# A change to a kernel

A Trainium2 kernel in Tile for eight cores. Each change is traced through the code before it is run; then its result is given, and at the end why.

## The inputs

From the reference program:

~~~python
D_MODEL = 1024
BATCH = 1
SEQ = 1024
DEPTH = 1
CHUNK = 64
EPS = 1e-6
D_MIX = D_MODEL
SB_HEADS = 8
SB_HEAD_DIM = 64
SB_WIDTH = SB_HEADS * SB_HEAD_DIM
SB_QBLOCK = 128
GDN_HEADS = 4
GDN_HEAD_DIM = 128
GDN_WIDTH = GDN_HEADS * GDN_HEAD_DIM
CONV_WIDTH = 4
SB_QKV_COLS = 3 * SB_WIDTH
GDN_QKV_COLS = 3 * GDN_WIDTH
GDN_GATE_COLS = GDN_WIDTH
IN_COLS = SB_QKV_COLS + GDN_QKV_COLS + GDN_GATE_COLS + 2 * GDN_HEADS
PEER_HEADS = 8
N_KEYS = 128
N_EXPERTS = N_KEYS * N_KEYS
PEER_TOPK = 16
PEER_QDIM = 256
PEER_HALF = PEER_QDIM // 2
PEER_TOKEN_BLOCK = 128
kernel_name = "hybrid_sbattn_gdn_peer_layer"
_drawn_inputs = setup_float32
def setup_float32(seed: int = 0) -> dict:
    key = jax.random.key(0)
    ks = jax.random.split(key, 18)
    f32 = jnp.float32
    nrm = lambda k, shape, sc: jax.random.normal(k, shape, f32) * sc
    dt = jnp.exp(jax.random.uniform(ks[8], (DEPTH, GDN_HEADS), f32, np.log(1e-3), np.log(1e-1)))
    return {
        "x": jax.random.normal(ks[0], (BATCH, SEQ, D_MODEL), f32),
        "norm1_w": 1.0 + nrm(ks[1], (DEPTH, D_MODEL), 0.02),
        "w_in": nrm(ks[2], (DEPTH, D_MODEL, IN_COLS), D_MODEL ** -0.5),
        "sb_q_norm_w": 1.0 + nrm(ks[3], (DEPTH, SB_HEAD_DIM), 0.02),
        "sb_k_norm_w": 1.0 + nrm(ks[4], (DEPTH, SB_HEAD_DIM), 0.02),
        "sb_out_norm_w": 1.0 + nrm(ks[5], (DEPTH, SB_WIDTH), 0.02),
        "gdn_conv_w": nrm(ks[6], (DEPTH, CONV_WIDTH, GDN_QKV_COLS), CONV_WIDTH ** -0.5),
        "gdn_a_log": jnp.log(jax.random.uniform(ks[7], (DEPTH, GDN_HEADS), f32, 1.0, 16.0)),
        "gdn_dt_bias": dt + jnp.log(-jnp.expm1(-dt)),
        "gdn_out_norm_w": 1.0 + nrm(ks[9], (DEPTH, GDN_HEAD_DIM), 0.02),
        "w_out": nrm(ks[10], (DEPTH, D_MIX, D_MODEL), D_MIX ** -0.5),
        "norm2_w": 1.0 + nrm(ks[11], (DEPTH, D_MODEL), 0.02),
        "peer_w_q": nrm(ks[12], (DEPTH, D_MODEL, PEER_HEADS * PEER_QDIM), D_MODEL ** -0.5),
        "peer_sub_keys_1": nrm(ks[13], (DEPTH, PEER_HEADS, N_KEYS, PEER_HALF), PEER_HALF ** -0.5),
        "peer_sub_keys_2": nrm(ks[14], (DEPTH, PEER_HEADS, N_KEYS, PEER_HALF), PEER_HALF ** -0.5),
        "peer_u": nrm(ks[15], (DEPTH, N_EXPERTS, D_MODEL), D_MODEL ** -0.5),
        "peer_v": nrm(ks[16], (DEPTH, N_EXPERTS, D_MODEL), PEER_TOPK ** -0.5),
    }
def setup_float32(seed=0):
    import zlib
    import numpy as np
    out = dict(_drawn_inputs(seed))
    spreads = {}
    factors = {'sb_q_norm_w': 5.4,
     'sb_k_norm_w': 6.286,
     'sb_out_norm_w': 10.346,
     'gdn_out_norm_w': 15.937,
     'norm2_w': 13.164}
    for name, (base, spread) in spreads.items():
        noise = np.random.default_rng([zlib.crc32(name.encode()), seed]).standard_normal(out[name].shape)
        drawn = base * np.exp(spread * noise) if base else spread * noise
        out[name] = __import__('jax').numpy.asarray(drawn.astype(out[name].dtype))
    for name, factor in factors.items():
        out[name] = (out[name] * factor).astype(out[name].dtype)
    return out
def setup_inputs():
    return {k: jnp.asarray(v).astype(jnp.bfloat16) for k, v in setup_float32(0).items()}
~~~

## The kernel

This version passes the check below. Parts that the changes do not touch are left out, as marked.

~~~python
from contextlib import ExitStack
import ml_dtypes
import numpy as np
import concourse.bass as bass
from concourse import mybir
from concourse.kernels.custom_comms.mesh import (
    tile_mesh_allgather_device,
    tile_mesh_alltoall_device,
    tile_mesh_reducescatter_device,
)
F32 = mybir.dt.float32
F16 = mybir.dt.float16
BF = mybir.dt.bfloat16
U32 = mybir.dt.uint32
AF = mybir.ActivationFunctionType
ALU = mybir.AluOpType
AX = mybir.AxisListType
EPS = 1e-6
GROUPS = [list(range(8))]
DBG = None
def input_shard_spec():
    all8 = ("core_a", "core_b", "hbm")
    return {
        "peer_u": (None, all8, None),
        "peer_v": (None, all8, None),
        "gdn_a_log": (None, ("core_a", "core_b")),
        "gdn_dt_bias": (None, ("core_a", "core_b")),
    }
def _consts():
    i = np.arange(128)
    p, f = i[:, None], i[None, :]
    c16 = [np.eye(128)]
# ... lines 33 to 55 stand in the diff
def bc_last(ap, n):
    return ap.unsqueeze(2).to_broadcast([ap.shape[0], ap.shape[1], n])
def kernel(tc, ins, outs):
    nc = tc.nc
    PE, ACT, DVE, POOL, SP = nc.tensor, nc.scalar, nc.vector, nc.gpsimd, nc.sync
    out = outs[0][0]
    pid = nc.partition_id()
    x = ins["x"][0]
    w_in = ins["w_in"][0]
    PS = bass.MemoryType.PSUM
    es = ExitStack()
    base = es.enter_context(tc.tile_pool(name="base", bufs=1))
    c16n, cbfn, c32n = _consts()
    c16 = base.tile([128, c16n.shape[1]], F16, name="c16")
    cbf = base.tile([128, cbfn.shape[1]], BF, name="cbf")
# ... lines 71 to 80 stand in the diff
    DVE.memset(lnq[:], float(np.log(128.0**-0.5)))
    one = base.tile([128, 1], F32, name="one")
    DVE.memset(one[:], 1.0)
    mhalf = base.tile([128, 16], F32, name="mhalf")
    DVE.memset(mhalf[:], -0.5)
    wfull = base.tile([128, 8, 128], F32, name="wfull")
    xown = base.tile([128, 1024], BF, name="xown")
    osend = base.tile([128, 8, 128], F32, name="osend")
    n2w = base.tile([128, 1024], BF, name="n2w")
    pid2 = pid // 2
    wv = w_in.rearrange("(k p) c -> p k c", p=128)
    right0 = ExitStack()
    UTp = right0.enter_context(tc.tile_pool(name="utp", bufs=1, side="right", reuse_waits="tile"))
    UT = UTp.tile([128, 8, 2048], BF, name="UT")
    right = ExitStack()
    A = right.enter_context(tc.tile_pool(name="ra", bufs=1, side="right"))
    pa = ExitStack()
    G = pa.enter_context(tc.tile_pool(name="g", bufs=1))
    US = pa.enter_context(tc.tile_pool(name="us", bufs=4))
    W16 = A.tile([128, 8, 520], F16, name="W16")
    wraw = W16[:].bitcast(BF)
    wg16 = A.tile([128, 8, 512], F16, name="wg16")
    wgraw = wg16[:].bitcast(BF)
# ... lines 104 to 140 stand in the diff
    PO = ps1.enter_context(tc.tile_pool(name="po", bufs=1, space=PS))
    def pjt(*shape):
        t = PJ.tile([128, 512], F32, name="pj")
        if len(shape) == 2:
            return t[:, 0 : shape[0] * shape[1]].rearrange("p (a b) -> p a b", a=shape[0])
        return t[:, 0 : shape[0]] if shape else t[:]
    ss1 = base.tile([128, 1], F32, name="ss1")
    rs1 = base.tile([128, 1], F32, name="rs1")
    xn = A.tile([128, 1024], F16, name="xn")
    hTo = A.tile([128, 8, 128], F16, name="hTo")
    hA = A.tile([128, 8, 8, 128], F16, name="hA")
    man = ExitStack()
    man.enter_context(tc.manual_schedule(engines={mybir.EngineType.Activation}))
    ACT.activation(osend[:].rearrange("p a b -> p (a b)"), xown[:], AF.Square, scale=1.0 / 32, accum_out=ss1[:])
    POOL.tensor_scalar(rs1[:], ss1[:], EPS, None, op0=ALU.add)
    POOL.tensor_tensor(rs1[:], rs1[:], mhalf[:, 0:1], op=ALU.pow)
    DVE.tensor_scalar(xn[:], xown[:], rs1[:, 0:1], None, op0=ALU.mult)
    pt = PT.tile([128, 8, 128], F16, name="pt")
    for k in range(8):
        PE.transpose(pt[:, k, :], xn[:, k * 128 : (k + 1) * 128], id16)
    DVE.tensor_copy(hTo[:], pt[:])
    tile_mesh_allgather_device(
        tc,
        hA[:].rearrange("p r k t -> p r (k t)"),
        hTo[:].rearrange("p k t -> p (k t)"),
# ... lines 166 to 176 stand in the diff
        for k in range(8):
            PE.transpose(ptu[:, k, :], ur[:, k * 128 : k * 128 + 128], idbf)
# ... lines 179 to 226 stand in the diff
        pj = pjt(4, 128)
        for b in range(4):
            for k in range(8):
                PE.matmul(pj[:, b, 0:72], hA[:, hf * 4 + b, k, :], W16[:, k, 448:520], start=k == 0, stop=k == 7)
        DVE.tensor_copy(ab[:, hf * 4 : hf * 4 + 4, :], pj[:, :, 64:72])
        DVE.tensor_copy(vnat[:, hf * 4 : hf * 4 + 4, :], pj[:, :, 0:64])
    W4 = pa.enter_context(tc.tile_pool(name="w4", bufs=1))
    g = G.tile([128, 8], F32, name="gg")
    beta = G.tile([128, 8], F32, name="beta")
    ya = G.tile([128, 8], F32, name="ya")
    t1 = G.tile([128, 8], F32, name="t1")
    t2 = G.tile([128, 8], F32, name="t2")
    nA = G.tile([128, 1], F32, name="nA")
    bcol = G.tile([128, 8], F32, name="bcol")
    ACT.preload_act_table_set("natural_log_exp_and_others")
    ACT.activation(nA[:], adtf[:, 0:1], AF.Exp)
    DVE.tensor_scalar(ya[:].unsqueeze(2), ab[:, :, bass.ds(pid2, 1)], adtf[:, 1:2], None, op0=ALU.add)
    DVE.tensor_copy(bcol[:].unsqueeze(2), ab[:, :, bass.ds(pid2 + 4, 1)])
    ACT.activation(t1[:], ya[:], AF.Abs)
    ACT.activation(t1[:], t1[:], AF.Exp, scale=-1.0)
    ACT.activation(t1[:], t1[:], AF.Ln, bias=one[:])
    DVE.tensor_scalar(t2[:], ya[:], 0.0, None, op0=ALU.max)
    DVE.tensor_tensor(t1[:], t1[:], t2[:], op=ALU.add)
    DVE.tensor_scalar(g[:], t1[:], nA[:, 0:1], -1.0, op0=ALU.mult, op1=ALU.mult)
    ACT.activation(bcol[:], bcol[:], AF.Exp, scale=-1.0)
    DVE.tensor_scalar(bcol[:], bcol[:], 1.0, None, op0=ALU.add)
    DVE.reciprocal(beta[:], bcol[:])
    GT = W4.tile([128, 8, 128], F32, name="GT", tag="gt")
    DVE.tensor_tensor(GT[:], bc_mid(tri32, 8), bc_last(g[:], 128), op=ALU.mult)
# ... lines 256 to 262 stand in the diff
    PE.matmul(pgc, tri32, g[:], start=True, stop=True)
    DVE.tensor_copy(Gc[:], pgc)
    expG = G.tile([128, 8], F32, name="expG")
    egl = G.tile([128, 8], F32, name="egl")
    eGL = G.tile([128, 8], F32, name="eGL")
    ACT.activation(expG[:], Gc[:], AF.Exp)
    ACT.activation(egl[:], Gbc[:, :, 127], AF.Exp)
    DVE.tensor_tensor(eGL[:], Gbc[:, :, 127], Gc[:], op=ALU.subtract)
    ACT.activation(eGL[:], eGL[:], AF.Exp)
    d1 = W4.tile([128, 8, 128], F32, name="d1", tag="gt")
# ... lines 273 to 280 stand in the diff
    POOL.tensor_tensor(E[:], E[:], bc_last(beta[:], 128), op=ALU.mult)
    def proj(c0, c1, hf):
        m = c1 - c0
        pj = pjt()
        for k in range(8):
            PE.matmul(pj[0:m, :], W16[:, k, c0:c1], hA[:, hf * 4 : hf * 4 + 4, k, :], start=k == 0, stop=k == 7)
# ... lines 287 to 350 stand in the diff
        h4 = slice(hf * 4, hf * 4 + 4)
        pkk = pjt(4, 128)
        for c in range(4):
            cs = slice((hf * 4 + c) * 128, (hf * 4 + c) * 128 + 128)
            PE.matmul(pkk[:, c, :], gq[:, 1, cs], gq[:, 1, cs], start=True, stop=True)
        DVE.tensor_tensor(AA[:, h4, :], pkk[:], E[:, h4, :], op=ALU.mult)
        pkq = pjt(4, 128)
        for c in range(4):
            cs = slice((hf * 4 + c) * 128, (hf * 4 + c) * 128 + 128)
            PE.matmul(pkq[:, c, :], gq[:, 1, cs], gq[:, 0, cs], start=True, stop=True)
        DVE.tensor_tensor(iT[:, h4, :], pkq[:], ET[:, h4, :], op=ALU.mult)
    rw = G.tile([128, 8, 192], F16, name="rw")
    kd = G.tile([128, 8, 128], F16, name="kd")
    bg = G.tile([128, 8], F32, name="bg")
    DVE.tensor_tensor(bg[:], beta[:], expG[:], op=ALU.mult)
    ptk = PT.tile([128, 8, 128], F16, name="pt")
    for c in range(8):
        PE.transpose(ptk[:, c, :], gq[:, 1, c * 128 : c * 128 + 128], id16)
    DVE.tensor_tensor(rw[:, :, 64:192], ptk[:], bc_last(bg[:], 128), op=ALU.mult)
    DVE.tensor_tensor(kd[:], ptk[:], bc_last(eGL[:], 128), op=ALU.mult)
    ptv = PT.tile([128, 8, 64], F16, name="pt")
    for c in range(8):
        PE.transpose(ptv[:, c, :], vs[:, c * 128 : c * 128 + 128], id16[0:64, 0:64])
    DVE.tensor_tensor(rw[:, :, 0:64], ptv[:], bc_last(beta[:], 64), op=ALU.mult)
    SB = pa.enter_context(tc.tile_pool(name="sb", bufs=2))
    def sb_a(i):
        L = 128 * (i + 1)
        s = SB.tile([128, 1025], F32, name="s")
        POOL.memset(s[:, L : L + 1], 1.0)
        for c0 in range(0, L, 512):
            n = min(512, L - c0)
            pz = pjt()
            PE.matmul(pz[:, 0:n], qT[:, 0, i * 128 : i * 128 + 128], qT[:, 1, c0 : c0 + n], start=True, stop=True)
            ACT.activation(s[:, c0 : c0 + n], pz[:, 0:n], AF.Sigmoid, scale=-0.125)
# ... lines 385 to 391 stand in the diff
        ptw = PT.tile([128, 8, 128], F16, name="pt")
        for kb in range(i + 1):
            PE.transpose(ptw[:, kb, :], w[:, kb * 128 : kb * 128 + 128], id16)
        wT = SB.tile([128, 8, 128], F16, name="wT")
        DVE.tensor_copy(wT[:, 0 : i + 1, :], ptw[:, 0 : i + 1, :])
        po = pjt()
        for kb in range(i + 1):
            PE.matmul(po[:, 0:64], wT[:, kb, :], vnat[:, kb, :], start=kb == 0, stop=kb == i)
        DVE.tensor_copy(osend[:, i, 0:64], po[:, 0:64])
    TU = pa.enter_context(tc.tile_pool(name="tu", bufs=2))
# ... lines 402 to 408 stand in the diff
            def uu(c):
                return id16 if l == 0 else Um[hf][:, c, :]
            def tt_(c):
                return id16 if l == 0 else Tm[hf][:, c, :]
            p1 = pjt(4, 128)
            for c in range(4):
                PE.matmul(p1[:, c, :], AA[:, hf * 4 + c, :], uu(c), start=True, stop=True)
            P1 = TU.tile([128, 4, 128], F16, name=f"P1{hf}")
            DVE.tensor_tensor(P1[:], p1, bc_mid(lmask[l], 4), op=ALU.mult)
            pu = pjt(4, 128)
            for c in range(4):
                PE.matmul(pu[:, c, :], id16, uu(c), start=True, stop=False)
                PE.matmul(pu[:, c, :], tt_(c), P1[:, c, :], start=False, stop=True)
            nU = TU.tile([128, 4, 128], F16, name=f"nU{hf}")
            ACT.copy(nU[:], pu)
            if l < 6:
                pt_ = pjt(4, 128)
                for c in range(4):
                    PE.matmul(pt_[:, c, :], P1[:, c, :], tt_(c), start=True, stop=True)
                nT = TU.tile([128, 4, 128], F16, name=f"nT{hf}")
                DVE.tensor_tensor(nT[:], pt_, bc_mid(id16, 4) if l == 0 else Tm[hf][:], op=ALU.add)
                Tm[hf] = nT
# ... lines 431 to 440 stand in the diff
        for c in range(2):
            cc = c2 * 2 + c
            PE.matmul(pw[:, c, :], Um[cc // 4][:, cc % 4, :], rw[:, cc, :], start=True, stop=True)
        ACT.copy(uw[:, c2 * 2 : c2 * 2 + 2, :], pw)
    MT = G.tile([128, 8, 128], F16, name="MT")
    RT = G.tile([128, 8, 128], F16, name="RT")
    for hf in range(2):
        pm = pjt(4, 128)
# ... lines 449 to 457 stand in the diff
            PE.matmul(pr[:, c, :], uw[:, cc, 64:192], iT[:, cc, :], start=True, stop=True)
        DVE.tensor_tensor(RT[:, hf * 4 : hf * 4 + 4, :], qdT[:, hf * 4 : hf * 4 + 4, :], pr[:], op=ALU.subtract)
    S16 = G.tile([128, 8, 64], F16, name="S16")
    pS = PO.tile([128, 8, 64], F32, name="pS")
    for c in range(7):
        PE.matmul(pS[:, c, :], kd[:, c, :], uw[:, c, 0:64], start=c == 0, stop=False, skip_group_check=True)
    for c in range(7):
        if c > 0:
            PE.matmul(pS[:, c, :], MT[:, c, :], S16[:, c - 1, :], start=False, stop=c == 6, skip_group_check=True)
        DVE.tensor_copy(S16[:, c, :], pS[:, c, :])
    pgo = pjt(8, 64)
    for c in range(8):
        PE.matmul(pgo[:, c, :], iT[:, c, :], uw[:, c, 0:64], start=True, stop=c == 0)
# ... lines 471 to 477 stand in the diff
    wqp = right.enter_context(tc.tile_pool(name="wqp", bufs=1, side="right", reuse_waits="tile"))
    wq = wqp.tile([128, 8, 2048], BF, name="wq")
    keysT = wqp.tile([128, 16, 128], BF, name="keysT")
    wout = wqp.tile([128, 8, 1024], BF, name="wout")
    wov = ins["w_out"][0]
    wqv = ins["peer_w_q"][0].rearrange("(k p) c -> p k c", p=128)
    SP.dma_start(out=wout[0:64, :, :], in_=wov[0:512, :].rearrange("(r p) d -> p r d", p=64))
    SP.dma_start(out=wout[64:128, :, :], in_=wov[512:1024, :].rearrange("(r p) d -> p r d", p=64))
    for k in range(0, 8, 2):
        SP.dma_start(out=wq[:, k : k + 2, :], in_=wqv[:, k : k + 2, :])
    for hh, nm in enumerate(["peer_sub_keys_1", "peer_sub_keys_2"]):
        kr = US.tile([128, 8, 128], BF, name="kraw", tag="ur")
        SP.dma_start(out=kr[:], in_=ins[nm][0].rearrange("h k d -> k h d"))
        ptu = PT.tile([128, 8, 128], BF, name="pt")
# ... lines 492 to 498 stand in the diff
    POOL.tensor_scalar(nss[:], nss[:], 1.0 / 64, EPS, op0=ALU.mult, op1=ALU.add)
# ... lines 500 to 515 stand in the diff
    P3 = ps3.enter_context(tc.tile_pool(name="p3", bufs=2, space=PS))
    P3c = ps3.enter_context(tc.tile_pool(name="p3c", bufs=2, space=PS))
    P3b = ps3.enter_context(tc.tile_pool(name="p3b", bufs=1, space=PS))
    msq = DP.tile([128, 8, 64], F32, name="msq")
    mss = DP.tile([128, 8], F32, name="mss")
    gss = DP.tile([128, 8], F32, name="gss")
    mix = DP.tile([128, 8, 128], F16, name="mix")
    DVE.tensor_tensor(msq[:], mixr[:, :, 64:128], mixr[:, :, 64:128], op=ALU.mult)
    DVE.tensor_reduce(mss[:], msq[:], axis=AX.X, op=ALU.add)
    DVE.tensor_tensor(
        gss[:].rearrange("p (a b) -> p a b", b=2),
        mss[:, 0::2].unsqueeze(2).to_broadcast([128, 4, 2]),
        mss[:, 1::2].unsqueeze(2).to_broadcast([128, 4, 2]),
        op=ALU.add,
    )
    POOL.tensor_scalar(gss[:], gss[:], 1.0 / 128, EPS, op0=ALU.mult, op1=ALU.add)
    POOL.tensor_tensor(gss[:], gss[:], mhalf[:, 0:8], op=ALU.pow)
# ... lines 533 to 559 left out
    tile_mesh_allgather_device(
# ... lines 561 to 564 left out
        replica_groups=GROUPS,
# ... lines 566 to 571 left out
    for hf in range(2):
# ... lines 573 to 578 left out
    for c4 in range(4):
        pq = P3.tile([128, 4, 128], F32, name="px")
        for c in range(4):
            cc = c4 * 4 + c
# ... lines 583 to 585 left out
    pscs = []
    for c4 in range(4):
        psc = P3c.tile([128, 4, 128], F32, name="psc")
        for c in range(4):
            PE.matmul(psc[:, c, :], qq[:, c4 * 4 + c, :], keysT[:, c4 * 4 + c, :], start=True, stop=True)
        pscs.append(psc)
    v16 = DP.tile([128, 16, 16], F32, name="v16")
    i16 = DP.tile([128, 16, 16], U32, name="i16")
    TK = D.enter_context(tc.tile_pool(name="tk", bufs=2))
    for hh in range(16):
        rep = TK.tile([128, 128], F32, name="rep")
        DVE.max(v16[:, hh, 0:8], pscs[hh // 4][:, hh % 4, :])
        DVE.match_replace(rep[:], v16[:, hh, 0:8], pscs[hh // 4][:, hh % 4, :], -3e38)
        DVE.max(v16[:, hh, 8:16], rep[:])
        DVE.max_index(i16[:, hh, 0:8], v16[:, hh, 0:8], pscs[hh // 4][:, hh % 4, :])
        DVE.max_index(i16[:, hh, 8:16], v16[:, hh, 8:16], rep[:])
# ... lines 602 to 649 stand in the diff
    DVE.tensor_copy(geT[:], pge[:])
    D.close()
    ps3.close()
    right.close()
    R2 = right0.enter_context(tc.tile_pool(name="r2", bufs=1, side="right", reuse_waits="tile"))
    V = R2.tile([128, 16, 1024], BF, name="V")
    vv = ins["peer_v"][0].rearrange("(e p) d -> p e d", p=128)
    for e in range(0, 16, 4):
        SP.dma_start(out=V[:, e : e + 4, :], in_=vv[:, e : e + 4, :])
    Gs = [R2.tile([128, 8, 16, 64], BF, name="Gs0")]
    Gr = [None, None]
    F = es.enter_context(tc.tile_pool(name="f", bufs=2, reuse_waits="tile"))
    PGG = es.enter_context(tc.tile_pool(name="pgb", bufs=2, space=PS))
# ... lines 663 to 681 stand in the diff
            Gs[0][:].rearrange("q s k t -> q s (k t)"),
            replica_groups=GROUPS,
        )
        for e in range(16):
            pu = PU.tile([128, 8, 64], F32, name="pu")
            for k in range(8):
                PE.matmul(
                    pu[:], UT[:, k, e * 128 : e * 128 + 128], hnA[:, :, k, p * 64 : p * 64 + 64], start=k == 0, stop=k == 7
                )
            ACT.activation(act[:, e, p], pu[:], AF.Gelu_apprx_tanh)
        for e in range(16):
            DVE.tensor_tensor(act[:, e, p], act[:, e, p], Gr[p][:, :, e, :], op=ALU.mult)
    for p in range(2):
        for m2 in range(2):
            part = F.tile([128, 2, 1024], BF, name="part")
            for mi in range(2):
# ... lines 698 to 713 left out
            tile_mesh_reducescatter_device(
# ... lines 715 to 718 left out
                replica_groups=GROUPS,
# ... lines 720 to 732 left out
~~~

## The check

Each version is built for the chip and then run in the instruction-level simulator with its race detector on. The run must end, and the outputs must be finite and agree with the reference within bounds. A version can fail by a data race, a semaphore race, a deadlock, NaN or inf, wrong values, a read of memory that it has not written, or a refusal by the build. The simulator fills memory that was never written with NaN and refuses most reads of bytes that still belong to an earlier tile. Tile gives a tile its slot at its first write; tiles of one tag take their slots in the order in which the code first writes them, while other ready work may be reordered; a deadlock over slots is found when the kernel is built. The race detector takes semaphore waits and drains, with what follows from them, as order. Queue order serves between TensorE's matmuls and transposes, except in the row-tile case below; on another engine it does not order a compute instruction's write after an earlier compute instruction's read, whatever the distance. It also counts as data races, when nothing orders them, two engines on one PSUM bank and 32-partition quadrant, reads included; two matmuls from different row tiles of one tiling mode into one bank and quadrant; and two Pool instructions in which different Q7 cores both read or both write the same 16 partitions, the cores being counted from each operand's start partition. A wait on an engine's compute instruction covers its earlier compute instructions. Most reads of SBUF or PSUM bytes last written under another tensor's name are refused, padding included.

## Change 1, to the kernel above

~~~diff
--- before.py
+++ after.py
@@ -33,23 +33,10 @@
     for l in range(7):
         up = ((f >> l) == (p >> l) + 1) & ((f >> (l + 1)) == (p >> (l + 1)))
         c16.append(-up.astype(np.float32))
-    m = np.zeros((128, 1024))
-    m[:, 896:] = f >= p
-    c16.append(m)
+    c16.append(f >= p)
     c16 = np.concatenate(c16, axis=1).astype(np.float16)
-    cbf = np.concatenate([np.eye(128), np.ones((128, 128)), np.broadcast_to(f, (128, 128))], axis=1)
-    cbf = cbf.astype(ml_dtypes.bfloat16)
-    c32 = np.concatenate(
-        [
-            np.eye(128),
-            np.ones((128, 128)),
-            (p <= f).astype(np.float32),
-            np.where(f < p, 0.0, -1e30),
-            np.where(f >= p, 0.0, -1e30),
-            np.broadcast_to(np.arange(16)[None, :], (128, 16)),
-        ],
-        axis=1,
-    ).astype(np.float32)
+    cbf = np.concatenate([np.eye(128), np.broadcast_to(f, (128, 128))], axis=1).astype(ml_dtypes.bfloat16)
+    c32 = np.concatenate([np.eye(128), (p <= f).astype(np.float32)], axis=1).astype(np.float32)
     return c16, cbf, c32
 def bc_mid(ap, n):
     return ap.unsqueeze(1).to_broadcast([ap.shape[0], n, ap.shape[1]])
@@ -71,10 +58,20 @@
     c32 = base.tile([128, c32n.shape[1]], F32, name="c32")
     id16 = c16[:, 0:128]
     lmask = [c16[:, 128 + 128 * l : 256 + 128 * l] for l in range(7)]
-    sbmask = c16[:, 1024:2048]
-    idbf, onesbf, iotabf = cbf[:, 0:128], cbf[:, 128:256], cbf[:, 256:384]
-    id32, ones32, tri32 = c32[:, 0:128], c32[:, 128:256], c32[:, 256:384]
-    negl, negu, iota16 = c32[:, 384:512], c32[:, 512:640], c32[:, 640:656]
+    sbmask = base.tile([128, 1024], F16, name="sbmask")
+    POOL.memset(sbmask[:, 0:896], 0.0)
+    idbf, iotabf = cbf[:, 0:128], cbf[:, 128:256]
+    id32, tri32 = c32[:, 0:128], c32[:, 128:256]
+    ones32 = base.tile([128, 128], F32, name="ones32")
+    POOL.memset(ones32[:], 1.0)
+    onesbf = base.tile([128, 128], BF, name="onesbf")
+    POOL.memset(onesbf[:], 1.0)
+    bdones = base.tile([128, 128], BF, name="bdones")
+    POOL.memset(bdones[:], 0.0)
+    POOL.memset(bdones[0:64, 0:64], 1.0)
+    POOL.memset(bdones[64:128, 64:128], 1.0)
+    negl = base.tile([128, 128], F32, name="negl")
+    negu = base.tile([128, 128], F32, name="negu")
     epst = base.tile([128, 1], F32, name="epst")
     DVE.memset(epst[:], EPS)
     lnq = base.tile([128, 1], F32, name="lnq")
@@ -104,37 +101,44 @@
     n1 = base.tile([128, 8], F32, name="n1")
     n1b = base.tile([128, 8], BF, name="n1b")
     adt = base.tile([128, 2], BF, name="adt")
-    sbqk = base.tile([64, 2], BF, name="sbqk")
+    sbqk = base.tile([128, 1], BF, name="sbqk")
     convw = base.tile([128, 3, 4], BF, name="convw")
     gow = base.tile([128, 128], BF, name="gow")
     sbow = A.tile([128, 512], BF, name="sbow")
     SP.dma_start(out=xown[:], in_=x[bass.ds(pid * 128, 128), :])
-    ACT.dma_start(out=c16[:], in_=nc.inline_tensor(c16n, name="c16n")[:, :])
-    ACT.dma_start(out=n1b[:], in_=ins["norm1_w"][0].rearrange("(k p) -> p k", p=128))
-    ACT.dma_start(out=cbf[:], in_=nc.inline_tensor(cbfn, name="cbfn")[:, :])
-    SP.dma_start(out=wraw[:, :, 512:520], in_=wv[:, :, 3584:3592])
+    SP.dma_start(out=c16[:, 0:128], in_=nc.inline_tensor(c16n[:, 0:128], name="c16a")[:, :])
+    SP.dma_start(out=n1b[:], in_=ins["norm1_w"][0].rearrange("(k p) -> p k", p=128))
     for o, n, off in [
         (448, 64, pid * 64 + 1024),
+        (512, 8, 3584),
+        (320, 128, pid2 * 128 + 2048),
+        (192, 128, pid2 * 128 + 1536),
         (0, 64, pid * 64),
-        (64, 64, pid * 64 + 2560),
-        (192, 128, pid2 * 128 + 1536),
-        (320, 128, pid2 * 128 + 2048),
-        (128, 64, pid * 64 + 512),
+        (64, 64, pid * 64 + 512),
+        (128, 64, pid * 64 + 2560),
     ]:
         SP.dma_start(out=wraw[:, :, o : o + n], in_=wv[:, :, bass.ds(off, n)])
-    SP.dma_start(out=wgraw[:, :, :], in_=wv[:, :, 3072:3584])
-    ACT.dma_start(out=c32[:], in_=nc.inline_tensor(c32n, name="c32n")[:, :])
-    ACT.dma_start(out=adt[:, 0:1], in_=ins["gdn_a_log"][0:1, 0:1].partition_broadcast(128))
-    ACT.dma_start(out=adt[:, 1:2], in_=ins["gdn_dt_bias"][0:1, 0:1].partition_broadcast(128))
+    SP.dma_start(out=cbf[:], in_=nc.inline_tensor(cbfn, name="cbfn")[:, :])
+    uv = ins["peer_u"][0].rearrange("(e p) d -> p e d", p=128)
+    urs = {}
+    def u_load(e):
+        urs[e] = US.tile([128, 1024], BF, name="ur", tag="ur")
+        SP.dma_start(out=urs[e][:], in_=uv[:, e, :])
+    SP.dma_start(out=c32[:], in_=nc.inline_tensor(c32n, name="c32n")[:, :])
+    SP.dma_start(out=adt[:, 0:1], in_=ins["gdn_a_log"][0:1, 0:1].partition_broadcast(128))
+    SP.dma_start(out=adt[:, 1:2], in_=ins["gdn_dt_bias"][0:1, 0:1].partition_broadcast(128))
     cw = ins["gdn_conv_w"][0]
-    ACT.dma_start(out=convw[:, 0, :], in_=cw[:, bass.ds(pid2 * 128, 128)].rearrange("j c -> c j"))
-    ACT.dma_start(out=convw[:, 1, :], in_=cw[:, bass.ds(pid2 * 128 + 512, 128)].rearrange("j c -> c j"))
-    ACT.dma_start(out=convw[64:128, 2, :], in_=cw[:, bass.ds(pid * 64 + 1024, 64)].rearrange("j c -> c j"))
-    ACT.dma_start(out=sbqk[:, 0:1], in_=ins["sb_q_norm_w"][0].unsqueeze(1))
-    ACT.dma_start(out=sbqk[:, 1:2], in_=ins["sb_k_norm_w"][0].unsqueeze(1))
-    ACT.dma_start(out=gow[:], in_=ins["gdn_out_norm_w"][0:1, :].partition_broadcast(128))
-    ACT.dma_start(out=sbow[:], in_=ins["sb_out_norm_w"][0:1, :].partition_broadcast(128))
-    ACT.dma_start(out=n2w[:], in_=ins["norm2_w"][0:1, :].partition_broadcast(128))
+    SP.dma_start(out=convw[:, 1, :], in_=cw[:, bass.ds(pid2 * 128 + 512, 128)].rearrange("j c -> c j"))
+    SP.dma_start(out=convw[:, 0, :], in_=cw[:, bass.ds(pid2 * 128, 128)].rearrange("j c -> c j"))
+    SP.dma_start(out=convw[0:64, 2, :], in_=cw[:, bass.ds(pid * 64 + 1024, 64)].rearrange("j c -> c j"))
+    for e in range(4):
+        u_load(e)
+    SP.dma_start(out=c16[:, 128:], in_=nc.inline_tensor(c16n[:, 128:].copy(), name="c16b")[:, :])
+    SP.dma_start(out=sbqk[0:64, 0:1], in_=ins["sb_q_norm_w"][0].unsqueeze(1))
+    SP.dma_start(out=sbqk[64:128, 0:1], in_=ins["sb_k_norm_w"][0].unsqueeze(1))
+    POOL.tensor_copy(sbmask[:, 896:1024], c16[:, 1024:1152])
+    POOL.tensor_scalar(negl[:], tri32, -1e30, None, op0=ALU.mult)
+    POOL.tensor_scalar(negu[:], tri32, 1e30, -1e30, op0=ALU.mult, op1=ALU.add)
     ps1 = ExitStack()
     PT = ps1.enter_context(tc.tile_pool(name="pt", bufs=2, space=PS))
     PJ = ps1.enter_context(tc.tile_pool(name="pj", bufs=5, space=PS))
@@ -166,11 +170,6 @@
         "R p f -> S p R f",
         replica_groups=GROUPS,
     )
-    uv = ins["peer_u"][0].rearrange("(e p) d -> p e d", p=128)
-    urs = {}
-    def u_load(e):
-        urs[e] = US.tile([128, 1024], BF, name="ur", tag="ur")
-        SP.dma_start(out=urs[e][:], in_=uv[:, e, :])
     def u_block(e):
         ur = urs.pop(e)
         ptu = PT.tile([128, 8, 128], BF, name="pt")
@@ -179,48 +178,34 @@
         ACT.copy(UT[:, :, e * 128 : e * 128 + 128], ptu[:])
         if e + 4 < 16:
             u_load(e + 4)
-    for e in range(4):
-        u_load(e)
     DVE.tensor_copy(n1[:], n1b[:])
+    for c0, c1 in [(448, 520), (320, 448), (192, 320), (0, 192)]:
+        for k in range(8):
+            DVE.tensor_scalar(W16[:, k, c0:c1], wraw[:, k, c0:c1], n1[:, k : k + 1], None, op0=ALU.mult)
     adtf = base.tile([128, 2], F32, name="adtf")
     DVE.tensor_copy(adtf[:], adt[:])
-    for k in range(8):
-        DVE.tensor_scalar(W16[:, k, :], wraw[:, k, :], n1[:, k : k + 1], None, op0=ALU.mult)
-    for k in range(8):
-        DVE.tensor_scalar(wg16[:, k, :], wgraw[:, k, :], n1[:, k : k + 1], None, op0=ALU.mult)
-    sbqkf = base.tile([64, 2], F32, name="sbqkf")
-    DVE.tensor_copy(sbqkf[:], sbqk[:])
     convf = base.tile([128, 3, 4], F32, name="convf")
     DVE.tensor_copy(convf[:, 0:2, :], convw[:, 0:2, :])
-    DVE.tensor_copy(convf[64:128, 2, :], convw[64:128, 2, :])
+    DVE.tensor_copy(convf[0:64, 2, :], convw[0:64, 2, :])
     dgs = []
     for w_ in range(3):
         dg = A.tile([128, 4, 128], BF, name=f"dg{w_}")
-        r0 = 64 if w_ == 2 else 0
+        m = 64 if w_ == 2 else 128
         for j in range(4):
-            DVE.tensor_scalar(dg[r0:128, j, :], idbf[r0:128, :], convf[r0:128, w_, j : j + 1], None, op0=ALU.mult)
+            DVE.tensor_scalar(dg[0:m, j, :], idbf[0:m, :], convf[0:m, w_, j : j + 1], None, op0=ALU.mult)
         dgs.append(dg)
-    for e in range(3):
+    sbqkf = base.tile([128, 1], F32, name="sbqkf")
+    DVE.tensor_copy(sbqkf[:], sbqk[:])
+    for e in range(8):
         u_block(e)
-    pg = pjt()
-    for k in range(8):
-        PE.matmul(pg, hTo[:, k, :], wg16[:, k, :], start=k == 0, stop=k == 7)
-    sg = A.tile([128, 512], F32, name="sg")
-    ACT.activation(sg[:], pg, AF.Silu)
-    POOL.tensor_tensor(
-        wfull[:, :, 64:128].rearrange("p (h r) d -> p h r d", r=2),
-        sg[:].rearrange("p (h r d) -> p h r d", h=4, r=2),
-        gow[:].rearrange("p (r d) -> p r d", r=2).unsqueeze(1).to_broadcast([128, 4, 2, 64]),
-        op=ALU.mult,
-    )
-    POOL.tensor_copy(wfull[:, :, 0:64], sbow[:].rearrange("p (r d) -> p r d", r=8))
-    for e in range(3, 6):
-        u_block(e)
-    qkraw = A.tile([64, 2, 1024], F32, name="qkraw")
+    SP.dma_start(out=wgraw[:, :, :], in_=wv[:, :, 3072:3584])
+    SP.dma_start(out=gow[:], in_=ins["gdn_out_norm_w"][0:1, :].partition_broadcast(128))
+    SP.dma_start(out=sbow[:], in_=ins["sb_out_norm_w"][0:1, :].partition_broadcast(128))
+    SP.dma_start(out=n2w[:], in_=ins["norm2_w"][0:1, :].partition_broadcast(128))
+    qkraw = A.tile([128, 1024], F32, name="qkraw")
     raws = [A.tile([128, 1027], F16, name=f"raw{i}") for i in range(3)]
     for i in range(3):
-        r0 = 64 if i == 2 else 0
-        POOL.memset(raws[i][r0:128, 0:3], 0.0)
+        POOL.memset(raws[i][:, 0:3], 0.0)
     vnat = G.tile([128, 8, 64], F16, name="vnat")
     ab = G.tile([128, 8, 8], F32, name="ab")
     for hf in range(2):
@@ -256,7 +241,7 @@
     Gbc = W4.tile([128, 8, 128], F32, name="Gbc")
     for hf in range(2):
         pgg = pjt(4, 128)
-        PE.matmul(pgg, ones32, GT[:, hf * 4 : hf * 4 + 4, :], start=True, stop=True)
+        PE.matmul(pgg, ones32[:], GT[:, hf * 4 : hf * 4 + 4, :], start=True, stop=True)
         ACT.copy(Gbc[:, hf * 4 : hf * 4 + 4, :], pgg)
     Gc = G.tile([128, 8], F32, name="Gc")
     pgc = pjt(8)
@@ -273,8 +258,8 @@
     E = W4.tile([128, 8, 128], F32, name="E")
     ET = d1
     POOL.tensor_tensor(d1[:], bc_last(Gc[:], 128), Gbc[:], op=ALU.subtract)
-    DVE.tensor_tensor(E[:], d1[:], bc_mid(negl, 8), op=ALU.add)
-    POOL.tensor_tensor(ET[:], bc_mid(negu, 8), d1[:], op=ALU.subtract)
+    DVE.tensor_tensor(E[:], d1[:], bc_mid(negl[:], 8), op=ALU.add)
+    POOL.tensor_tensor(ET[:], bc_mid(negu[:], 8), d1[:], op=ALU.subtract)
     ACT.activation(E[:], E[:], AF.Exp)
     ACT.activation(ET[:], ET[:], AF.Exp)
     ACT.activation(Gbc[:], Gbc[:], AF.Exp)
@@ -287,64 +272,88 @@
         return pj
     def hs_(hf):
         return slice(hf * 512, hf * 512 + 512)
-    for hf in range(2):
-        pj = proj(0, 128, hf)
-        DVE.tensor_copy(raws[2][64:128, 3 + hf * 512 : 515 + hf * 512], pj[64:128, :])
-        ACT.copy(qkraw[:, 0, hs_(hf)], pj[0:64, :])
-    for hf in range(2):
-        DVE.tensor_copy(raws[1][:, 3 + hf * 512 : 515 + hf * 512], proj(320, 448, hf))
-    for hf in range(2):
-        DVE.tensor_copy(raws[0][:, 3 + hf * 512 : 515 + hf * 512], proj(192, 320, hf))
+    def rsl(hf):
+        return slice(3 + hf * 512, 515 + hf * 512)
+    N = pa.enter_context(tc.tile_pool(name="n", bufs=2))
     qs = W4.tile([128, 1024], F32, name="qs")
     ks = W4.tile([128, 1024], F32, name="ks")
     vs = G.tile([64, 1024], F16, name="vs")
     qT = G.tile([64, 2, 1024], F16, name="qT")
     gq = G.tile([128, 2, 1024], F16, name="gq")
-    for i, dst in [(2, vs), (1, ks), (0, qs)]:
+    sqs = {}
+    def conv(i, hf):
+        m = 64 if i == 2 else 128
+        pj = pjt()
+        for j in range(4):
+            PE.matmul(
+                pj[0:m, :],
+                dgs[i][0:m, j, 0:m],
+                raws[i][0:m, hf * 512 + j : hf * 512 + j + 512],
+                start=j == 0,
+                stop=j == 3,
+            )
+        return pj
+    def conv_silu(i, dst):
         for hf in range(2):
-            r0, m = (64, 64) if i == 2 else (0, 128)
-            pj = pjt()
-            for j in range(4):
-                PE.matmul(
-                    pj[0:m, :],
-                    dgs[i][r0:128, j, r0:128],
-                    raws[i][r0:128, hf * 512 + j : hf * 512 + j + 512],
-                    start=j == 0,
-                    stop=j == 3,
-                )
-            ACT.activation(dst[:, hs_(hf)], pj[0:m, :], AF.Silu)
-    for hf in range(2):
-        pj = proj(128, 192, hf)
-        DVE.tensor_copy(qkraw[:, 1, hs_(hf)], pj[0:64, :])
+            ACT.activation(dst[:, hs_(hf)], conv(i, hf), AF.Silu)
+            sqs[i, hf] = N.tile([128, 512], BF, name="sqq", tag="sqq", bufs=4)
+            DVE.tensor_tensor(sqs[i, hf][:], dst[:, hs_(hf)], dst[:, hs_(hf)], op=ALU.mult)
+    def rnorm(sq, ones, bias, scale):
+        pj = pjt()
+        PE.matmul(pj, ones[:], sq[:], start=True, stop=True)
+        rr = N.tile([128, 512], F32, name="rr", tag="rr")
+        ACT.activation(rr[:], pj, AF.Ln, bias=epst[:], scale=scale)
+        ACT.activation(rr[:], rr[:], AF.Exp, scale=-0.5, bias=bias)
+        return rr
+    for hf in range(2):
+        ACT.copy(raws[1][:, rsl(hf)], proj(320, 448, hf))
+    for hf in range(2):
+        ACT.copy(raws[0][:, rsl(hf)], proj(192, 320, hf))
+    conv_silu(1, ks)
+    conv_silu(0, qs)
+    for k in range(8):
+        DVE.tensor_scalar(wg16[:, k, :], wgraw[:, k, :], n1[:, k : k + 1], None, op0=ALU.mult)
+    pg = pjt()
+    for k in range(8):
+        PE.matmul(pg, hTo[:, k, :], wg16[:, k, :], start=k == 0, stop=k == 7)
+    sg = A.tile([128, 512], F32, name="sg")
+    ACT.activation(sg[:], pg, AF.Silu)
     ACT.preload_act_table_set("natural_log_exp_and_others")
-    N = pa.enter_context(tc.tile_pool(name="n", bufs=2))
-    for i, src in [(1, ks), (0, qs)]:
-        for hf in range(2):
-            sqq = N.tile([128, 512], BF, name="sqq2", tag="sqq")
-            POOL.tensor_tensor(sqq[:], src[:, hs_(hf)], src[:, hs_(hf)], op=ALU.mult)
-            pj = pjt()
-            PE.matmul(pj, onesbf, sqq[:], start=True, stop=True)
-            rr = N.tile([128, 512], F32, name="rr2", tag="rr")
-            ACT.activation(rr[:], pj, AF.Ln, bias=epst[:])
-            if i == 0:
-                ACT.activation(rr[:], rr[:], AF.Exp, scale=-0.5, bias=lnq[:])
-            else:
-                ACT.activation(rr[:], rr[:], AF.Exp, scale=-0.5)
-            DVE.tensor_tensor(gq[:, i, hs_(hf)], src[:, hs_(hf)], rr[:], op=ALU.mult)
-    for i in range(2):
-        for hf in range(2):
-            sqq = N.tile([64, 512], BF, name="sqq", tag="sqq")
-            DVE.tensor_tensor(sqq[:], qkraw[:, i, hs_(hf)], qkraw[:, i, hs_(hf)], op=ALU.mult)
-            pj = pjt()
-            PE.matmul(pj[0:64, :], onesbf[0:64, 0:64], sqq[:], start=True, stop=True)
-            rr = N.tile([64, 512], F32, name="rr", tag="rr")
-            ACT.activation(rr[:], pj[0:64, :], AF.Ln, bias=epst[0:64], scale=1.0 / 64)
-            ACT.activation(rr[:], rr[:], AF.Exp, scale=-0.5)
+    for hf in range(2):
+        rr = rnorm(sqs[1, hf], onesbf, 0.0, 1.0)
+        DVE.tensor_tensor(gq[:, 1, hs_(hf)], ks[:, hs_(hf)], rr[:], op=ALU.mult)
+    for hf in range(2):
+        DVE.tensor_copy(qkraw[:, hs_(hf)], proj(0, 128, hf))
+    for hf in range(2):
+        rr = rnorm(sqs[0, hf], onesbf, lnq[:], 1.0)
+        DVE.tensor_tensor(gq[:, 0, hs_(hf)], qs[:, hs_(hf)], rr[:], op=ALU.mult)
+    for hf in range(2):
+        ACT.copy(raws[2][0:64, rsl(hf)], proj(128, 192, hf)[0:64, :])
+    for hf in range(2):
+        sqq = N.tile([128, 512], BF, name="sqq", tag="sqq", bufs=4)
+        DVE.tensor_tensor(sqq[:], qkraw[:, hs_(hf)], qkraw[:, hs_(hf)], op=ALU.mult)
+        rr = rnorm(sqq, bdones, 0.0, 1.0 / 64)
+        for i in range(2):
+            ps_ = slice(i * 64, i * 64 + 64)
             DVE.scalar_tensor_tensor(
-                qT[:, i, hs_(hf)], qkraw[:, i, hs_(hf)], sbqkf[:, i : i + 1], rr[:], op0=ALU.mult, op1=ALU.mult
+                qT[:, i, hs_(hf)], qkraw[ps_, hs_(hf)], sbqkf[ps_, 0:1], rr[ps_, :], op0=ALU.mult, op1=ALU.mult
             )
+    for hf in range(2):
+        pj = conv(2, hf)
+        sv = N.tile([64, 512], F32, name="sv", tag="rr")
+        ACT.activation(sv[:], pj[0:64, :], AF.Sigmoid)
+        DVE.tensor_tensor(vs[:, hs_(hf)], pj[0:64, :], sv[:], op=ALU.mult)
+    POOL.tensor_tensor(
+        wfull[:, :, 64:128].rearrange("p (h r) d -> p h r d", r=2),
+        sg[:].rearrange("p (h r d) -> p h r d", h=4, r=2),
+        gow[:].rearrange("p (r d) -> p r d", r=2).unsqueeze(1).to_broadcast([128, 4, 2, 64]),
+        op=ALU.mult,
+    )
+    POOL.tensor_copy(wfull[:, :, 0:64], sbow[:].rearrange("p (r d) -> p r d", r=8))
     qdT = G.tile([128, 8, 128], F16, name="qdT")
     POOL.tensor_tensor(qdT[:], gq[:, 0, :].rearrange("p (c i) -> p c i", c=8), Gbc[:], op=ALU.mult)
+    IE = G.tile([128, 8, 128], F16, name="IE")
+    POOL.tensor_tensor(IE[:], bc_mid(id32, 8), bc_last(egl[:], 128), op=ALU.mult)
     AA = G.tile([128, 8, 128], F16, name="AA")
     iT = G.tile([128, 8, 128], F16, name="iT")
     for hf in range(2):
@@ -385,7 +394,7 @@
         DVE.tensor_tensor_scan(
             s[:, 0:L][:, ::-1], s[:, 0:L][:, ::-1], sbmask[:, 1024 - L : 1024][:, ::-1], 1.0, op0=ALU.mult, op1=ALU.max
         )
-        w = SB.tile([128, 1024], F16, name="w")
+        w = SB.tile([128, 1024], F16, name="w", bufs=3)
         POOL.tensor_tensor(w[:, 0:L], s[:, 1 : L + 1], s[:, 0:L], op=ALU.subtract)
         return w
     def sb_b(i, w):
@@ -402,7 +411,6 @@
     Tm = [None, None]
     Um = [None, None]
     sbw = {0: sb_a(0)}
-    sb_b(0, sbw[0])
     for l in range(7):
         for hf in range(2):
             h4 = slice(hf * 4, hf * 4 + 4)
@@ -431,10 +439,9 @@
             Um[hf] = nU
         sbw[l + 1] = sb_a(l + 1)
         if l:
-            sb_b(l, sbw[l])
-        if l < 5:
-            u_block(6 + 2 * l)
-            u_block(7 + 2 * l)
+            sb_b(l - 1, sbw[l - 1])
+        if l in (0, 2, 4, 6):
+            u_block(8 + l // 2)
     uw = G.tile([128, 8, 192], F16, name="uw")
     for c2 in range(4):
         pw = pjt(2, 192)
@@ -449,9 +456,7 @@
         for c in range(4):
             cc = hf * 4 + c
             PE.matmul(pm[:, c, :], uw[:, cc, 64:192], kd[:, cc, :], start=True, stop=True)
-        for c in range(4):
-            cc = hf * 4 + c
-            DVE.scalar_tensor_tensor(MT[:, cc, :], id32, egl[:, cc : cc + 1], pm[:, c, :], op0=ALU.mult, op1=ALU.subtract)
+        DVE.tensor_tensor(MT[:, hf * 4 : hf * 4 + 4, :], IE[:, hf * 4 : hf * 4 + 4, :], pm, op=ALU.subtract)
         pr = pjt(4, 128)
         for c in range(4):
             cc = hf * 4 + c
@@ -471,7 +476,10 @@
         if c > 0:
             PE.matmul(pgo[:, c, :], RT[:, c, :], S16[:, c - 1, :], start=False, stop=True)
     DVE.tensor_copy(osend[:, :, 64:128], pgo)
-    sb_b(7, sbw[7])
+    for i in range(6, 8):
+        sb_b(i, sbw[i])
+    for e in range(12, 16):
+        u_block(e)
     man.close()
     right.close()
     right = ExitStack()
@@ -492,7 +500,7 @@
         for h in range(8):
             PE.transpose(ptu[:, h, :], kr[:, h, :], idbf)
         ACT.copy(keysT[:].rearrange("p (h u) k -> p h u k", u=2)[:, :, hh, :], ptu[:])
-    nsq = base.tile([128, 8, 64], F32, name="nsq")
+    nsq = N.tile([128, 8, 64], F32, name="nsq", tag="rr")
     nss = base.tile([128, 8], F32, name="nss")
     DVE.tensor_tensor(nsq[:], osend[:, :, 0:64], osend[:, :, 0:64], op=ALU.mult)
     DVE.tensor_reduce(nss[:], nsq[:], axis=AX.X, op=ALU.add)
@@ -500,16 +508,16 @@
     POOL.tensor_tensor(nss[:], nss[:], mhalf[:, 0:8], op=ALU.pow)
     DVE.tensor_tensor(osend[:, :, 0:64], osend[:, :, 0:64], bc_last(nss[:], 64), op=ALU.mult)
     ps1.close()
-    mixr = base.tile([128, 8, 128], F32, name="mixr")
-    tile_mesh_alltoall_device(tc, mixr[:], osend[:], replica_groups=GROUPS)
     pa.close()
     C = es.enter_context(tc.tile_pool(name="c", bufs=1, reuse_waits="tile"))
     act = C.tile([128, 16, 2, 8, 64], BF, name="act")
     hnA = C.tile([128, 8, 8, 128], F16, name="hnA")
-    geT = C.tile([128, 3, 128], F32, name="geT")
+    geT = C.tile([128, 3, 128], BF, name="geT")
     x2s = C.tile([128, 2, 4, 128], F32, name="x2s")
     D = ExitStack()
     DP = D.enter_context(tc.tile_pool(name="d", bufs=1, reuse_waits="tile"))
+    mixr = DP.tile([128, 8, 128], F32, name="mixr")
+    tile_mesh_alltoall_device(tc, mixr[:], osend[:], replica_groups=GROUPS)
     x2 = DP.tile([128, 1024], F32, name="x2")
     PU = es.enter_context(tc.tile_pool(name="pu", bufs=3, space=PS))
     ps3 = ExitStack()
@@ -602,48 +610,63 @@
     i16f = DP.tile([128, 8, 2, 16], BF, name="i16f")
     DVE.tensor_copy(i16f[:].rearrange("p h u i -> p (h u) i"), i16[:])
     vh = v16[:].rearrange("p (h u) i -> p h u i", u=2)
-    cand = DP.tile([128, 8, 256], F32, name="cand")
-    for h in range(8):
+    cand = DP.tile([128, 8, 64], F32, name="cand")
+    for i0, ni, nj, o in [(0, 1, 16, 0), (1, 1, 8, 16), (2, 2, 8, 24), (4, 4, 4, 40), (8, 8, 1, 56)]:
         DVE.tensor_tensor(
-            cand[:, h, :].rearrange("p (i j) -> p i j", i=16),
-            bc_last(vh[:, h, 0, :], 16),
-            bc_mid(vh[:, h, 1, :], 16),
+            cand[:, :, o : o + ni * nj].rearrange("p h (i j) -> p h i j", i=ni),
+            vh[:, :, 0, i0 : i0 + ni].unsqueeze(3).to_broadcast([128, 8, ni, nj]),
+            vh[:, :, 1, 0:nj].unsqueeze(2).to_broadcast([128, 8, ni, nj]),
             op=ALU.add,
         )
     bst = DP.tile([128, 8, 16], F32, name="bst")
     cix = DP.tile([128, 8, 16], U32, name="cix")
     for h in range(8):
-        rep = TK.tile([128, 256], F32, name="rep2")
+        rep = TK.tile([128, 64], F32, name="rep2")
         DVE.max(bst[:, h, 0:8], cand[:, h, :])
         DVE.match_replace(rep[:], bst[:, h, 0:8], cand[:, h, :], -3e38)
         DVE.max(bst[:, h, 8:16], rep[:])
         DVE.max_index(cix[:, h, 0:8], bst[:, h, 0:8], cand[:, h, :])
         DVE.max_index(cix[:, h, 8:16], bst[:, h, 8:16], rep[:])
     ge = DP.tile([128, 3, 8, 16], F32, name="ge")
+    gz = DP.tile([128, 8], F32, name="gz")
     DVE.tensor_tensor(ge[:, 2], bst[:], bc_last(bst[:, :, 0], 16), op=ALU.subtract)
     ACT.activation(ge[:, 2], ge[:, 2], AF.Exp)
-    gz = DP.tile([128, 8], F32, name="gz")
-    DVE.tensor_reduce(gz[:], ge[:, 2], axis=AX.X, op=ALU.add)
-    DVE.reciprocal(gz[:], gz[:])
-    DVE.tensor_tensor(ge[:, 2], ge[:, 2], bc_last(gz[:], 16), op=ALU.mult)
-    cpt = DP.tile([128, 2, 8, 16], U32, name="cpt")
-    DVE.tensor_scalar(cpt[:, 0], cix[:], 4, None, op0=ALU.logical_shift_right)
-    DVE.tensor_scalar(cpt[:, 1], cix[:], 15, None, op0=ALU.bitwise_and)
+    cx = cix[:].rearrange("p h r -> p (h r)")
+    cu = DP.tile([128, 4, 128], U32, name="cu")
+    cf = DP.tile([128, 3, 128], F32, name="cf")
+    cp = DP.tile([128, 2, 128], BF, name="cp")
+    DVE.tensor_scalar(cu[:, 0], cx, 3, None, op0=ALU.logical_shift_right)
+    DVE.tensor_scalar(cu[:, 1], cx, 2, None, op0=ALU.logical_shift_right)
+    DVE.tensor_scalar(cu[:, 2], cx, 7, None, op0=ALU.bitwise_and)
+    DVE.tensor_scalar(cu[:, 3], cx, 3, None, op0=ALU.bitwise_and)
+    DVE.tensor_copy(cf[:, 2], cx)
+    DVE.tensor_scalar(cf[:, 0], cu[:, 0], -1.0, 0.0, op0=ALU.add, op1=ALU.max)
+    DVE.tensor_scalar(cf[:, 1], cu[:, 1], -6.0, None, op0=ALU.add)
+    DVE.tensor_tensor(cf[:, 0], cf[:, 0], cf[:, 1], op=ALU.max)
+    DVE.scalar_tensor_tensor(cp[:, 0], cf[:, 2], -48.0, cf[:, 0], op0=ALU.add, op1=ALU.max)
+    DVE.tensor_scalar(cf[:, 0], cf[:, 2], 56.0, None, op0=ALU.is_lt)
+    DVE.tensor_tensor(cf[:, 0], cf[:, 0], cu[:, 3], op=ALU.mult)
+    DVE.tensor_tensor(cf[:, 1], cu[:, 2], cu[:, 3], op=ALU.subtract)
+    DVE.scalar_tensor_tensor(cf[:, 1], cf[:, 2], 40.0, cf[:, 1], op0=ALU.is_lt, op1=ALU.mult)
+    DVE.tensor_tensor(cf[:, 0], cf[:, 0], cf[:, 1], op=ALU.add)
+    DVE.tensor_tensor(cf[:, 1], cf[:, 2], cu[:, 2], op=ALU.subtract)
+    DVE.scalar_tensor_tensor(cf[:, 1], cf[:, 2], 16.0, cf[:, 1], op0=ALU.is_lt, op1=ALU.mult)
+    DVE.tensor_tensor(cp[:, 1], cf[:, 0], cf[:, 1], op=ALU.add)
     for u in range(2):
         eq = TK.tile([128, 128, 16], BF, name="eq")
-        DVE.tensor_tensor(
-            eq[:],
-            bc_last(cpt[:, u].rearrange("p h r -> p (h r)"), 16),
-            bc_mid(iota16, 128),
-            op=ALU.is_equal,
-        )
+        DVE.tensor_tensor(eq[:], bc_last(cp[:, u], 16), bc_mid(iotabf[:, 0:16], 128), op=ALU.is_equal)
         DVE.tensor_tensor(
             eq[:].rearrange("p (h r) i -> p h r i", h=8),
             eq[:].rearrange("p (h r) i -> p h r i", h=8),
             i16f[:, :, u, :].unsqueeze(2).to_broadcast([128, 8, 16, 16]),
             op=ALU.mult,
         )
-        DVE.tensor_reduce(ge[:, u].rearrange("p h r -> p (h r)"), eq[:], axis=AX.X, op=ALU.add)
+        for n in (8, 4, 2):
+            DVE.tensor_tensor(eq[:, :, 0:n], eq[:, :, 0:n], eq[:, :, n : 2 * n], op=ALU.add)
+        DVE.tensor_tensor(ge[:, u].rearrange("p h r -> p (h r)"), eq[:, :, 0], eq[:, :, 1], op=ALU.add)
+    DVE.tensor_reduce(gz[:], ge[:, 2], axis=AX.X, op=ALU.add)
+    DVE.reciprocal(gz[:], gz[:])
+    DVE.tensor_tensor(ge[:, 2], ge[:, 2], bc_last(gz[:], 16), op=ALU.mult)
     pge = P3b.tile([128, 3, 128], F32, name="pge", tag="pm")
     for u in range(3):
         PE.transpose(pge[:, u, :], ge[:, u].rearrange("p h r -> p (h r)"), id32)
@@ -663,19 +686,19 @@
     PV = es.enter_context(tc.tile_pool(name="pv", bufs=3, space=PS))
     for p in range(2):
         Gr[p] = R2.tile([128, 8, 16, 64], BF, name="Gr", tag="Gr")
-        for t4 in range(16):
-            O1 = F.tile([128, 4, 128], BF, name="O1")
-            O2 = F.tile([128, 4, 128], BF, name="O2")
-            pgb = PGG.tile([128, 4, 128], F32, name="pgb")
-            for t in range(4):
-                tt = p * 64 + t4 * 4 + t
-                DVE.tensor_scalar(O1[:, t, :], iotabf, geT[:, 0, tt : tt + 1], geT[:, 2, tt : tt + 1], op0=ALU.is_equal, op1=ALU.mult)
-                DVE.tensor_scalar(O2[:, t, :], iotabf, geT[:, 1, tt : tt + 1], None, op0=ALU.is_equal)
-                PE.matmul(pgb[:, t, :], O2[:, t, :], O1[:, t, :], start=True, stop=True)
-            ACT.copy(
-                Gs[0][:, :, :, t4 * 4 : t4 * 4 + 4],
-                pgb[:].rearrange("q t (s k) -> q s k t", s=8),
-            )
+        for t8 in range(8):
+            O = F.tile([128, 2, 8, 128], BF, name="O")
+            O1 = F.tile([128, 8, 128], BF, name="O1")
+            ts = slice(p * 64 + t8 * 8, p * 64 + t8 * 8 + 8)
+            for u in range(2):
+                DVE.tensor_tensor(O[:, u], bc_mid(iotabf, 8), bc_last(geT[:, u, ts], 128), op=ALU.is_equal)
+            POOL.tensor_tensor(O1[:], O[:, 0], bc_last(geT[:, 2, ts], 128), op=ALU.mult)
+            for t2 in range(2):
+                pgb = PGG.tile([128, 4, 128], F32, name="pgb")
+                for t in range(4):
+                    PE.matmul(pgb[:, t, :], O[:, 1, t2 * 4 + t, :], O1[:, t2 * 4 + t, :], start=True, stop=True)
+                t0 = t8 * 8 + t2 * 4
+                ACT.copy(Gs[0][:, :, :, t0 : t0 + 4], pgb[:].rearrange("q t (s k) -> q s k t", s=8))
         tile_mesh_alltoall_device(
             tc,
             Gr[p][:].rearrange("q r k t -> q r (k t)"),
~~~

### Trace

1. The diff in order.
 - `_consts`: c16 becomes 128+7·128+128 = 1152 columns, cbf 256, c32 256.
 - Setup: sbmask, ones32, onesbf, bdones, negl and negu become base tiles, filled by Pool.
 - Loads: ACT DMAs move to SP, c16 loads in two pieces, sbqk is [128,1], convw row 2 uses partitions 0:64, and the u loads come earlier.
 - W16 scaling runs in column chunks. u_blocks 0..7 run first, and the gate weights load later.
 - qkraw is [128,1024].
 - The projection, convolution and norm section is rewritten (pool N, tags sqq with bufs=4 and rr; sv).
 - IE is new and MT uses it.
 - w has bufs=3, sb_b trails sb_a by two, and the u_blocks are respread.
 - nsq moves to N, mixr to DP, and geT is BF.
 - The candidate list shrinks to 64 with a new index decode. The one-hot build is batched, with one product on Pool.

2. Constants. `c16[:, 1024:1152]` is the last block, f >= p, and it fills sbmask 896:1024; the memset fills 0:896. For L = 128 the scan reads 896:1024, and for L = 1024 all of it. negl = tri·(-1e30) is -1e30 where p <= f and zero where f < p, as the old table. negu = tri·1e30 - 1e30 is 0 where p <= f and -1e30 elsewhere, with no inf. All bytes have a writer under the read name. `c16n[:, 0:128]` is passed as a strided view while the other piece is copied; how inline_tensor serializes a view is not visible, so a small doubt remains.

3. bdones. Three Pool memsets: 128 partitions, then `[0:64, 0:64]`, then `[64:128, 64:128]`. In the third, cores counted from partition 64 make core 0 write 64–79, which core 4 wrote in the first, and the bytes overlap. Is the pair ordered? The Trainium skill (GPSIMD Engine Reference) says consecutive Pool instructions are no barrier between cores and that a semaphore wait is needed. Both writes go through one tile, and Tile tracks write-after-write on tile accesses and generates the waits. The tracked dependency closes it, provided same-engine waits on Pool are not dropped; the printed code cannot show the emitted wait, so this stays the main race doubt.

4. Weight columns. W16 holds q at 0:64, k at 64:128, GDN v at 128:192, GDN q at 192:320, GDN k at 320:448, sb v at 448:512, a/b at 512:520. The DMAs put offsets pid·64, pid·64+512, pid·64+2560, 1536, 2048, 1024 and 3584 there. The chunks (448,520), (320,448), (192,320), (0,192) cover all 520 columns once. `proj(320, 448)` fills raws[1], `proj(192, 320)` raws[0], `proj(128, 192)` rows 0:64 of raws[2]. Taps: convw[0:64,2] takes offset pid·64+1024, the GDN v channels.

5. Convolution. For i = 2, dg is written on [0:64] and read as `dgs[i][0:m, j, 0:m]`; raws[2][0:64] has columns 0:3 from memset and 3:1027 from the two copies. At hf = 1, j = 3 the slice is 515:1027, the end of the tile. For v, `ACT.activation(sv[:], pj[0:64, :], AF.Sigmoid)` precedes the DVE product; DVE needs sv, so the two reads of the bank do not overlap. The product has one PSUM input.

6. q/k norm. Rows 0:64 are q and 64:128 k. bdones sums each half separately, scale 1/64 gives the mean. `qkraw[ps_]`, `sbqkf[ps_, 0:1]` and `rr[ps_]` all start at partition 64 for i = 1, so the SBUF inputs share a quadrant; the output starts at 0, which the Vector page's hang clause does not concern. sbqk is filled by two 64-row DMAs before sbqkf reads it.

7. Slots in N. sqq: four tiles sqs[1,0], sqs[1,1], sqs[0,0], sqs[0,1] fill four slots. The fifth needs the matmul on sqs[1,0], which stands earlier in the code. rr has two slots: each is released by the DVE product before the third is first written. sv has the same tag, released by the vs product. ACT is in code order, and each ACT operation waits only on instructions written earlier. No cycle appears. nsq uses rr before `pa.close()`.

8. Trailing of sb_b. At l = 0, w0 and w1 exist. At l = 1 w2 is made, then sb_b(0). At l = 2 w3 takes w0's slot, already released. At l = 6 w7 takes w4's slot, released by sb_b(4) at l = 5; sb_b(5) follows, then 6 and 7. Three slots suffice.

9. u blocks. Loads 0..3 fill US's four slots; u_block(e) frees slot e and loads e+4. Order is 0..7, then 8 to 11 at l = 0, 2, 4, 6, then 12..15. All sixteen blocks of UT are written, and kraw takes the ur tag afterwards.

10. IE. `bc_mid(id32, 8)` times egl gives the scaled identity, which MT subtracts pm from. Operands are SBUF and one PSUM; the Pool instruction touches SBUF only. One extra F16 rounding is small.

11. Space. Base changes by -1792+2048-512+512-1600+1536-2048-4096, about -5950 bytes. In the first phase A loses 4096, G gains 2048, N 2048 and SB 2048. The whole first phase shrinks. DP takes mixr's 4096 and cand drops from 8192 to 2048. F grows by 8192 after D is closed; UT, V, Gs and Gr are 98304 bytes, C about 54000, base about 21 KiB, so about 190 KiB with F's O, O1 and part, below 208.

12. mixr. It now lies where pa's tiles lay and peers write into it. Can a peer write early? Tile exempts a collective's ready signals because its peers wait for them, so the remote writes follow a signal that must follow the reuse waits on this tile. The inner body of the collective is not printed. mixr is read by msq while DP is open, and geT leaves before `D.close()`.

13. Candidates. Segments: c 0–15 is i=0; 16–23 i=1; 24–39 i=2,3 with j<8; 40–55 i=4..7 with j<4; 56–63 i=8..15 with j=0. Every pair with (i+1)(j+1) <= 16 is present, so the top 16 are present. The i decode: c=35 gives max(3, 2)=3; 44 gives max(4,5)=5; 55 gives max(5,7,7)=7; 60 gives max(6,9,12)=12. The j decode: c=13 gives 1+4+8=13; 29 gives 1+4=5; 46 gives 2; 60 gives 0. Intermediates go negative only in fp32 outputs.

14. One-hot sums. eq has one nonzero per row, at most 127, so BF adds 16→8→4→2→1 are exact. They are elementwise adds, not a reduction. gz is computed after ge[:, 2] is exponentiated and before the multiply.

15. Expert gates. BF geT keeps indices up to 127 exact; the gate previously rounded to BF in O1 anyway. For t8 = 0, ts = 0:8, t2 = 1 uses columns 4..7 and t0 = 4; for p = 1, t8 = 7, ts = 120:128, t0 = 60. O[:,1] is stationary and O1 moving, as O2 and O1 were.

16. Weighing. No certain fault was found. The riskiest new accesses are the overlapping bdones memsets, closed by `POOL.memset(bdones[64:128, 64:128], 1.0)` being a tracked write to the same tile, and mixr in reused memory, closed by the collective's ready signal. The forecast is a pass, with a data race as the next possibility.

Verdict before the run: it passes the check (chance of passing: 77 in 100).

### Result

The version passed the check.

## Why change 1 passed

A near version read memory that it had not written, or went out of bounds:

~~~text
concourse.bass_interp.WorkerFailure: Worker process crashed during simulation: 1 (exit code 1), 2 (exit code 1), 3 (exit code 1), 4 (exit code 1), 5 (exit code 1), 8 (exit code 1)
Worker 1 raised RuntimeError: Attempt to read data for sbuf tensor c16_104 (id: 6) accessed memory that's uninitialized
(The other workers' errors are in this exception's `raised`, and on stderr.)
~~~

From that version to this one:

~~~diff
--- before.py
+++ after.py
@@ -61,5 +61,4 @@
     sbmask = base.tile([128, 1024], F16, name="sbmask")
     POOL.memset(sbmask[:, 0:896], 0.0)
-    POOL.tensor_copy(sbmask[:, 896:1024], c16[:, 1024:1152])
     idbf, iotabf = cbf[:, 0:128], cbf[:, 128:256]
     id32, tri32 = c32[:, 0:128], c32[:, 128:256]
@@ -74,6 +73,4 @@
     negl = base.tile([128, 128], F32, name="negl")
     negu = base.tile([128, 128], F32, name="negu")
-    POOL.tensor_scalar(negl[:], tri32, -1e30, None, op0=ALU.mult)
-    POOL.tensor_scalar(negu[:], tri32, 1e30, -1e30, op0=ALU.mult, op1=ALU.add)
     epst = base.tile([128, 1], F32, name="epst")
     DVE.memset(epst[:], EPS)
@@ -140,4 +137,7 @@
     SP.dma_start(out=sbqk[0:64, 0:1], in_=ins["sb_q_norm_w"][0].unsqueeze(1))
     SP.dma_start(out=sbqk[64:128, 0:1], in_=ins["sb_k_norm_w"][0].unsqueeze(1))
+    POOL.tensor_copy(sbmask[:, 896:1024], c16[:, 1024:1152])
+    POOL.tensor_scalar(negl[:], tri32, -1e30, None, op0=ALU.mult)
+    POOL.tensor_scalar(negu[:], tri32, 1e30, -1e30, op0=ALU.mult, op1=ALU.add)
     ps1 = ExitStack()
     PT = ps1.enter_context(tc.tile_pool(name="pt", bufs=2, space=PS))
~~~

The easiest place to break is the fill of the constants that this change derives on chip. c16 now arrives in two DMAs, `SP.dma_start(out=c16[:, 0:128], ...)` early and `c16[:, 128:]` after the u loads, while sbmask, negl and negu are computed by Pool from c16 and c32.

Tile takes dependencies from the order in which the code writes accesses: a read written before its DMA has no producer to wait for, and the later DMA becomes a write after a read.

Here `POOL.tensor_copy(sbmask[:, 896:1024], c16[:, 1024:1152])` stands below the DMA of `c16[:, 128:]`, and both `POOL.tensor_scalar` lines on `tri32` stand below the DMA of c32. Each read therefore waits for its bytes.

The near version had the three Pool lines beside the tile declarations, above every c16 and c32 load. Its run stopped with "sbuf tensor c16_104 ... accessed memory that's uninitialized". The message names c16, and the moved read of c16 is the tensor_copy; the c32 reads had the same order, but the message shown does not name them. The rule comes from Tile's access history; the message shows the read.

The trace in hindsight. The forecast was right, but step 2 closed the deciding place by "All bytes have a writer under the read name" without comparing the position of the Pool reads with the c16 and c32 DMAs. The order that keeps the version right was never stated.

Step 11 is false: "-1792+2048-512+512-1600+1536-2048-4096, about -5950 bytes". cbf drops by 256 bytes and ones32 (512), onesbf (256), bdones (256), negl and negu (512 each) are added; sbmask adds 2048, c16 loses 1792, c32 loses 1600, nsq 2048, mixr 4096. The sum is about -5700 (-5696 without the few bytes of sbqk and sbqkf); the step's conclusion that the first phase shrinks stands.

The pass settles step 2's doubt about the strided view, step 3's about bdones and step 12's about mixr, in the simulator only. Step 12 rested on the unprinted collective body; its sentence on ready signals does not carry the point, because that exemption concerns the edges that `tc.issue_after` adds, not the reuse waits on a destination tile.

To carry over. When a change replaces loaded constants by ones computed on chip, or splits their load, check that each computing line stands in the code below the DMA that fills exactly the bytes it reads.
